# A change to a kernel

A Trainium2 kernel in raw Bass. Each change is traced through the code before it is run; then its result is given, and at the end why.

## The inputs

From the reference program:

~~~python
D_MODEL = 1024
BATCH = 1
SEQ = 256
DEPTH = 2
N_MIXERS = 3
CHUNK = 64
D_FF = 2816
LN_EPS = 1e-5
NORM_EPS = 1e-6
DN_ALPHA = (2 * DEPTH) ** 0.25
DN_BETA = (8 * DEPTH) ** -0.25
GLA_HEADS = 4
GLA_DK = D_MODEL // (2 * GLA_HEADS)
GLA_DV = D_MODEL // GLA_HEADS
GLA_KEY = GLA_HEADS * GLA_DK
GLA_VAL = GLA_HEADS * GLA_DV
GLA_RANK = 16
GLA_TAU = 16.0
GLA_SPLITS = (GLA_KEY, GLA_KEY, GLA_VAL, GLA_VAL, GLA_RANK)
RET_HEADS = 4
RET_DK = D_MODEL // RET_HEADS
RET_DV = 2 * D_MODEL // RET_HEADS
RET_KEY = RET_HEADS * RET_DK
RET_VAL = RET_HEADS * RET_DV
RET_SPLITS = (RET_KEY, RET_KEY, RET_VAL, RET_VAL)
ROPE_BASE = 10000.0
SSD_INNER = 2 * D_MODEL
SSD_HEADDIM = 64
SSD_HEADS = SSD_INNER // SSD_HEADDIM
SSD_GROUPS = 4
SSD_HPG = SSD_HEADS // SSD_GROUPS
SSD_STATE = 128
SSD_CONV = 4
SSD_CONV_DIM = SSD_INNER + 2 * SSD_GROUPS * SSD_STATE
SSD_SPLITS = (SSD_INNER, SSD_CONV_DIM, SSD_HEADS)
N_LAYERS_A = len(range(0, DEPTH, N_MIXERS))
DEPTH_2 = 1
HEAD_DIM = 64
def setup_inputs(seed=0):
    out = dict(first_inputs(seed))
    for name, value in second_inputs(seed + 1).items():
        if name != "x":
            out[name + "_2"] = value
    return out
def setup_inputs(seed=0):
    import zlib
    import numpy as np
    out = dict(_drawn_inputs(seed))
    spreads = {}
    factors = {'gla_b_gate': 5.616,
     'gla_norm_g': 8.0,
     'ret_norm_g': 24.624,
     'b_forget_2': 64.0,
     'ln1_b_2': 2.925,
     'ln2_b_2': 2.869}
    for name, (base, spread) in spreads.items():
        noise = np.random.default_rng([zlib.crc32(name.encode()), seed]).standard_normal(out[name].shape)
        drawn = base * np.exp(spread * noise) if base else spread * noise
        out[name] = __import__('jax').numpy.asarray(drawn.astype(out[name].dtype))
    for name, factor in factors.items():
        out[name] = (out[name] * factor).astype(out[name].dtype)
    return out
~~~

## The kernel

This version passes the check below. Parts that the changes do not touch are left out, as marked.

~~~python
from contextlib import ExitStack
import concourse.bass as bass
import numpy as np
from concourse import mybir
F32 = mybir.dt.float32
F32R = mybir.dt.float32r
U32 = mybir.dt.uint32
ALU = mybir.AluOpType
ACT = mybir.ActivationFunctionType
AX_X = mybir.AxisListType.X
P = 128
D = 1024
# ... lines 13 to 16 left out
TILE = 2048
POOL_COLS = 1024
LAST_COLS = 256
RING = 3
ROW_START = 24
D_FF = 2816
FFN_STEPS = D_FF // 256
GLA_HEADS, GLA_DK, GLA_DV, GLA_RANK, GLA_TAU = 4, 128, 256, 16, 16.0
CHUNK = 64
RET_HEADS, RET_DK, RET_DV = 4, 256, 512
HEADS, HEAD_DIM = 8, 64
IDX_HEADS = 16
TOPK = 64
SMALL = 96
FF2 = 4096
FF2_STEPS = FF2 // 512
ALPHA = 4.0 ** 0.25
ALPHA_2 = 2.0 ** 0.25
LN_EPS, NORM_EPS = 1e-5, 1e-6
NEG = -3.0e38
TAKEN = -3.4e38
CAUSAL = P + TOK
FFN_TILES = 3 * FFN_STEPS
GLA_UNITS, RET_UNITS, SEC_UNITS = 6, 12, 11
N_FFN0 = 0
N_GLA = N_FFN0 + FFN_TILES
N_GLA_OUT = N_GLA + 2 * GLA_UNITS
N_FFN1 = N_GLA_OUT + 4
N_FFN2 = N_FFN1 + FFN_TILES
N_RET = N_FFN2 + FFN_TILES
N_RET_OUT = N_RET + 2 * RET_UNITS
N_FFN3 = N_RET_OUT + 8
N_SEC = N_FFN3 + FFN_TILES
N_MERGE = N_SEC + 2 * SEC_UNITS
# ... lines 51 to 56 stand in the diff
    with ctx:
        def sb(name, shape, dt=F32, where=ctx):
            return where.enter_context(nc.sbuf_tensor(name, shape, dt))
        def sem(name):
            return ctx.enter_context(nc.semaphore(name))
        row_sum = sb("row_sum", [P, 2 * TB])
        minus_mean = sb("minus_mean", [P, TB])
        scaled_mean = sb("scaled_mean", [P, TB, 2])
        moment = sb("moment", [P, TB, 4])
        ln_rstd = sb("ln_rstd", [P, TB])
        stats = sb("stats", [P, 8, 6])
        mv = sb("mean_var", [P, 8, 2])
        rstd = sb("rstd", [P, 8])
        minus_half = sb("minus_half", [P, 8])
        g_bg = sb("gla_b_gate", [P, GLA_HEADS])
        g_ss = sb("gla_sumsq", [P, 8])
        a_pick = sb("att_pick", [P, P], F32R)
        a_bf = sb("att_b_forget", [P, HEADS], F32)
        a_top = sb("att_top8", [P, 8], F32)
        a_max = sb("att_max", [P, 2, TB, HEADS], F32)
        a_sum = sb("att_sum", [P, TB, HEADS], F32)
        sb("to_a_row", [P, ROW_START])
        w_hi = sb("weights_hi", [P, RING, TILE], F32R)
        w_lo = sb("weights_lo", [P, RING, TILE], F32R)
        raw = sb("weights_raw", [P, RING, TILE])
        x_both = sb("operand", [P, KC, 2, TOK], F32R)
        x_hi, x_lo = x_both[:, :, 0, :], x_both[:, :, 1, :]
        xn = sb("normalised", [P, TB, D])
# ... lines 85 to 183 left out
            gated = a_v[:, 1]
            merged = xn
        weight_loaded = [sem(f"weight_loaded{i}") for i in range(RING)]
        hi_split = sem("hi_split")
        piece_hi = sem("piece_hi")
        piece_split = sem("piece_split")
        lo_split = sem("lo_split")
        weights_used = sem("weights_used")
        pair_free = [sem("pair_free0"), sem("pair_free1")]
        x_loaded, ident_loaded = [sem("x_loaded0"), sem("x_loaded1")], sem("ident_loaded")
        warm_ready = sem("warm_ready")
        chunks_loaded = [sem(f"chunks_loaded{g}") for g in range(KC // 2)]
        quarter_loaded, half_loaded = [sem(f"quarter_loaded{k}") for k in range(3)], sem("half_loaded")
        x_hi_done, x_hi_rest, x_lo_done = sem("x_hi_done"), sem("x_hi_rest"), sem("x_lo_done")
        first_hi, first_lo = sem("first_hi"), sem("first_lo")
        consts_loaded = sem("consts_loaded")
        acc_ready = sem("acc_ready")
        evacuated, mean_ready = sem("evacuated"), sem("mean_ready")
        last_centred, last_scaled, last_done = sem("last_centred"), sem("last_scaled"), sem("last_done")
        half_moment, surplus_ready = [sem(f"half_moment{b}") for b in range(2)], sem("surplus_ready")
        var_ready, rstd_ready = sem("var_ready"), sem("rstd_ready")
        xn_ready, resid_ready = sem("xn_ready"), sem("resid_ready")
        rows_loaded = sem("rows_loaded")
        turned, turned_hi, operand_ready = sem("turned"), sem("turned_hi"), sem("operand_ready")
        silu_done, hid_done = sem("silu_done"), sem("hid_done")
        against_lo_copied, gate_summed, up_summed = sem("against_lo_copied"), sem("gate_summed"), sem("up_summed")
        hid_turned, hid_hi_done, hid_ready = sem("hid_turned"), sem("hid_hi_done"), sem("hid_ready")
        gla_half, gv_split, gs_hi, gs_split = sem("gla_half"), sem("gv_split"), sem("gs_hi"), sem("gs_split")
# ... lines 212 to 217 stand in the diff
        exp_ready, dec_ready = sem("exp_ready"), sem("dec_ready")
        gs_ready, gs_masked = sem("gs_ready"), sem("gs_masked")
        gla_o = sem("gla_o")
        ss_ready, gate_ready, mixed = sem("ss_ready"), sem("gate_ready"), sem("mixed")
        rot_ready, rope_done = sem("rot_ready"), sem("rope_done")
        rs_ready, rs_decayed = sem("rs_ready"), sem("rs_decayed")
        rs_hi, rs_split, v_split = sem("rs_hi"), sem("rs_split"), sem("v_split")
        ret_o, ret_normed = sem("ret_o"), sem("ret_normed")
        unit_copied = sem("unit_copied")
        small_ready, small_copied = sem("small_ready"), sem("small_copied")
        small_turned, wf_copied, ki_doubled = sem("small_turned"), sem("wf_copied"), sem("ki_doubled")
        tail_hi_done, tail_ready = sem("tail_hi_done"), sem("tail_ready")
        dots_ready, relu_done, dots_used = sem("dots_ready"), sem("relu_done"), sem("dots_used")
        lf_exp, lf_ln, lf_ready, cum_f, cT_copied = sem("lf_exp"), sem("lf_ln"), sem("lf_ready"), sem("cum_f"), sem("cT_copied")
        pick_copied, cT_split = sem("pick_copied"), sem("cT_split")
        lf_in = sem("lf_in")
        logits_ready, max_ready, exp_done = sem("logits_ready"), sem("max_ready"), sem("exp_done")
        weight_ready, p_ready = sem("weight_ready"), sem("p_ready")
        p_turned, pt_act, pt_dve = sem("p_turned"), sem("pt_act"), sem("pt_dve")
        o_ready, o_hi_done, o_done = sem("o_ready"), sem("o_hi_done"), sem("o_done")
        sb_z, sb_masked, sb_ln, sb_l, sb_hi, sb_lo, sb_later, sb_t, sb_exp, sums_copied = (
            sem(n) for n in ("sb_z", "sb_masked", "sb_ln", "sb_l", "sb_hi", "sb_lo", "sb_later", "sb_t", "sb_exp", "sums_copied"))
        sig_done, up_used, merged_ready = sem("sig_done"), sem("up_used"), sem("merged_ready")
        pairs = [work[:, 0:2, :], work[:, 2:4, :]]
        quarter_pair = [pairs[0], pairs[0], pairs[1], pairs[0]]
        ret_hi = lambda c: r_hi2[:, c:c + 2, :] if c < KC else x_hi[:, c - KC:c - KC + 2, :]
        block_acc = lambda tb: acc[:, 2 * tb:2 * tb + 2, :]
        slot_of = lambda n: n % RING
# ... lines 246 to 271 left out
        def _(sp):
# ... lines 273 to 276 left out
            def load_quarter(k):
                sp.dma_start(raw[:, 0, k * NCOL:(k + 1) * NCOL], first_tile[k]).then_inc(quarter_loaded[k] if k < 3 else weight_loaded[0], 16)
# ... lines 279 to 284 left out
            sp.dma_start(raw[:, 1, 0:D], second_tile[0]).then_inc(half_loaded, 16)
            load_chunks(3)
            sp.dma_start(raw[:, 1, D:], second_tile[1]).then_inc(weight_loaded[1], 16)
            sp.dma_start(raw[:, 2, :], io["weights"][2]).then_inc(weight_loaded[2], 16)
            sp.dma_start(ident, io["constants"][:, 0, :]).then_inc(ident_loaded, 16)
            rounds = (N_TILES - RING) // RING
            with sp.Fori(0, rounds) as i:
                for n in range(RING, 2 * RING):
                    src = io["weights"][bass.ds(sp.snap(i * RING + n), 1)].rearrange("a p n -> (a p) n")
                    sp.wait_ge(lo_split, i * RING + (n - RING + 1))
                    sp.dma_start(raw[:, n % RING, :], src).then_inc(weight_loaded[n % RING], 16)
            for n in range(RING * (rounds + 1), N_TILES):
                sp.wait_ge(lo_split, n - RING + 1)
                sp.dma_start(raw[:, n % RING, :], io["weights"][n]).then_inc(weight_loaded[n % RING], 16)
# ... lines 299 to 307 left out
        def _(pool):
# ... lines 309 to 312 left out
                pool.wait_ge(pool_step, step[0])
            powers = [0]
            def inverse_root(out, n, var=None, scale=1.0, eps=0.0):
                powers[0] += 1
                pool.wait_ge(var_ready, powers[0])
                if var is not None:
                    link(nc.gpsimd.tensor_scalar(out, var, scale, eps, ALU.mult, ALU.add))
                nc.gpsimd.tensor_tensor(out, out, minus_half[:, 0:n], ALU.pow).then_inc(rstd_ready, 1)
            link(nc.gpsimd.memset(minus_half[:, :], -0.5))
            def split_lo_piece(n, ln):
                s = slot_of(n)
                pool.wait_ge(piece_hi, ln)
                nc.gpsimd.tensor_tensor(w_lo[:, s, 0:POOL_COLS], raw[:, s, 0:POOL_COLS], w_hi[:, s, 0:POOL_COLS].bitcast(F32),
                                        ALU.subtract).then_inc(piece_split, 1)
            def load_rows(ln):
                for j in range(2):
                    pool.dma_start(ln_rows[:, j, :], io["ln_rows"][2 * (ln - 1) + j:2 * (ln - 1) + j + 1, :]
                                   .to_broadcast([P, D])).then_inc(rows_loaded, 16)
            def residual(tb, alpha):
                nc.gpsimd.tensor_scalar(resid[:, tb, :], xn[:, tb, :], alpha, 0.0, ALU.mult, ALU.add).then_inc(resid_ready, 1)
            def layer_norm(ln):
                for tb in range(TB):
                    inverse_root(ln_rstd[:, tb:tb + 1], 1)
                    if ln < 8 and tb == 0:
                        pool.wait_ge(xn_ready, 4 * (ln - 1) + 2)
                        split_lo_piece(LAYER_STARTS[ln] + 1, ln)
                if ln < 8:
                    pool.wait_ge(xn_ready, 4 * ln)
                    for tb in range(TB):
                        residual(tb, ALPHA if ln < 6 else ALPHA_2)
                    load_rows(ln + 1)
            pool.wait_ge(x_lo_done, KC // 2)
            for tb in range(TB):
                pool.wait_ge(lo_split, 4 * tb + 8)
                pool.dma_start(xn[:, tb, :], io["x"][tb]).then_inc(x_loaded[tb], 16)
# ... lines 348 to 360 stand in the diff
                    pool.wait_ge(rot_ready, 2 * u + j + 1)
                    head = 2 * (u % 2) + j
                    qk = r_qk[:, u // 2, 2 * head:2 * head + 2, :]
                    by_cos, by_sin = r_rot[:, j, 0], r_rot[:, j, 1]
                    nc.gpsimd.tensor_tensor(qk[:, 0, :], by_cos[:, 0, :], by_sin[:, 1, :], ALU.subtract)
                    nc.gpsimd.tensor_tensor(qk[:, 1, :], by_sin[:, 0, :], by_cos[:, 1, :], ALU.add).then_inc(rope_done, 1)
            pool.wait_ge(ret_loaded, 32)
            def head_gain(h):
                pool.wait_ge(unit_copied, 3 + h)
                for tb in range(TB):
                    cols = slice(h * RET_DV, (h + 1) * RET_DV)
                    last = nc.gpsimd.tensor_tensor(r_g[:, tb, cols], r_g[:, tb, cols], r_gain, ALU.mult)
                last.then_inc(gate_ready, 1)
            head_gain(0)
            inverse_root(rstd[:, 0:4], 4, mv[:, 0:4, 1], 1.0, NORM_EPS)
            head_gain(1)
            inverse_root(rstd[:, 4:8], 4, mv[:, 4:8, 1], 1.0, NORM_EPS)
# ... lines 378 to 383 stand in the diff
                    pool.wait_ge(weight_ready, 3 * br + g + 1)
                    for h in heads:
                        p = a_p[:, h, block_cols(tb)]
                        last = nc.gpsimd.tensor_scalar(p, p, a_sum[:, tb, h:h + 1], 0.0, ALU.mult, ALU.add)
                    last.then_inc(p_ready, 1)
            layer_norm(7)
            layer_norm(8)
            pool.wait_ge(last_scaled, 1)
            nc.gpsimd.tensor_tensor(xn[:, 1, D - LAST_COLS:], squares[:, 0:LAST_COLS], ln_rows[:, 1, D - LAST_COLS:], ALU.add).then_inc(last_done, 1)
        @block.scalar
        def _(act):
            step = [0]
            def link(ins):
                step[0] += 1
                ins.then_inc(act_step, 1)
                act.wait_ge(act_step, step[0])
            def split_hi(n, i=0, first_piece=False):
                if n >= N_TILES:
                    return
                s = slot_of(n)
                act.wait_ge(weight_loaded[s], i * 16 + 16 * (n // RING + 1))
                if n >= RING:
                    act.wait_ge(weights_used, i * RING + (n - RING + 1))
                if first_piece:
                    nc.scalar.activation(w_hi[:, s, 0:POOL_COLS], raw[:, s, 0:POOL_COLS], ACT.Copy).then_inc(piece_hi, 1)
                whole = slice(POOL_COLS if first_piece else 0, 2 * D)
                nc.scalar.activation(w_hi[:, s, whole], raw[:, s, whole], ACT.Copy).then_inc(hi_split, 1)
            def turn_hi(what, hi, banks, swap=0):
                for b in banks:
                    act.wait_ge(turned, turns[what] + b + 1)
                    nc.scalar.activation(hi[:, 2 * b:2 * b + 2, :], two(work[:, (b + swap) % 4, :]), ACT.Copy).then_inc(turned_hi, 1)
            def rows_hi(what, tb, banks, which=(0, 1)):
                for b in which:
                    act.wait_ge(turned, turns[what] + 2 * tb + b + 1)
                    nc.scalar.activation(x_hi[:, 4 * b:4 * b + 4, tb * P:(tb + 1) * P],
                                         banks[:, b, :].rearrange("p (c t) -> p c t", c=4),
                                         ACT.Copy).then_inc(turned_hi, 1)
            def layer_norm(ln, end):
                for tb in range(TB):
                    act.wait_ge(mean_ready, 2 * (ln - 1) + tb + 1)
                    for b in range(2):
                        cols = slice(b * NCOL, (b + 1) * NCOL)
                        act.wait_ge(evacuated, 4 * (ln - 1) + 2 * tb + b + 1)
                        nc.scalar.activation(squares[:, cols], acc[:, 2 * tb + b, :], ACT.Square, bias=scaled_mean[:, tb, b:b + 1],
                                             scale=D ** -0.5, accum_out=moment[:, tb, b:b + 1]).then_inc(half_moment[b], 1)
                    act.wait_ge(half_moment[1], 2 * (ln - 1) + tb + 1)
                    act.wait_ge(surplus_ready, 2 * (ln - 1) + tb + 1)
                    nc.scalar.activation(ln_rstd[:, tb:tb + 1], moment[:, tb, 3:4], ACT.Identity, bias=moment[:, tb, 1:2],
                                         scale=-1.0).then_inc(var_ready, 1)
                    if ln == 8 and tb == 1:
                        act.wait_ge(last_centred, 1)
                        act.wait_ge(rstd_ready, 2 * 8 + 2 + 2)
                        nc.scalar.activation(squares[:, 0:LAST_COLS], acc[:, 3, NCOL - LAST_COLS:], ACT.Copy,
                                             scale=ln_rstd[:, 1:2]).then_inc(last_scaled, 1)
                    if ln == 8:
                        continue
                    if tb == 0 and ln != 2:
                        split_hi(end)
                    if tb == 0 and ln == 2:
                        split_hi(end + 1, first_piece=True)
                    if tb == 1:
                        split_hi(end + 2)
                    rows_hi(f"ln{ln}", tb, block_acc(tb))
                    if tb == 0 and ln != 2:
                        split_hi(end + 1, first_piece=True)
            def ffn(n0, f):
                j0 = f * FFN_STEPS
# ... lines 451 to 456 stand in the diff
                silu(n0, pairs[0][:, :, 0:TOK])
                split_hi(n0 + 4)
                act.wait_ge(hid_turned, f + 1)
                hidden_hi(j0, 0, two(acc[:, 3, :]))
                def last_step(j, n):
                    split_hi(n + 2)
                    against_lo_half(f"ffn{f}", 0, n, pairs[0], gate_up[:, 0:2, :])
                    act.wait_ge(last_gate_summed, f + 1)
                    nc.scalar.activation(silu_g[:, :, :], gate_up[:, 0:2, :], ACT.Silu).then_inc(silu_done, 1)
                    split_hi(n + 3)
                    split_hi(n + 4)
                    act.wait_ge(hid_done, j0 + j + 1)
                    hidden_hi(j0 + j, j % 3, hid[:, 0:2, :])
                def summed_step(j, i=0):
                    ahead = n0 + (3 * j + 1 if j > 1 else 5)
# ... lines 472 to 477 stand in the diff
                    act.wait_ge(gate_summed, i * 3 + summed_before(f, j) + 1)
                    nc.scalar.activation(silu_g[:, :, :], gate_up[:, 0:2, :], ACT.Silu).then_inc(silu_done, 1)
                    act.wait_ge(hid_done, i * 3 + j0 + j + 1)
                    hidden_hi(j0 + j, j % 3, hid[:, 0:2, :], i)
                    split_hi(ahead + 1, 3 * i)
                for j in range(1, 4):
                    summed_step(j)
                with act.Fori(0, 2) as i:
                    for j in range(4, 7):
                        summed_step(j, i)
                last_step(10, n0 + 28)
            def against_lo_half(what, half, n, banks, out, scale=1.0):
                if half:
                    act.wait_ge(weights_used, n + 2)
                else:
                    act.wait_ge(half_ready, half_value(what))
                nc.scalar.activation(out, against_lo(banks), ACT.Copy, scale=scale).then_inc(wide_copied, 1)
            def unit(n, u, out, func=ACT.Copy, scale=1.0):
                split_hi(n + 3)
                act.wait_ge(weights_used, n + 2)
                src = pairs[u % 2]
                ins = nc.scalar.activation(out, src, func, scale=scale)
                ins.then_inc(pair_free[u % 2], 1)
                split_hi(n + 4)
            def quarter_hi_first(n, k):
                cols = slice(k * NCOL, (k + 1) * NCOL)
                act.wait_ge((half_loaded if k < 2 else weight_loaded[1]) if n else quarter_loaded[k] if k < 3 else weight_loaded[0], 16)
                nc.scalar.activation(w_hi[:, n, cols], raw[:, n, cols], ACT.Copy).then_inc(first_hi if k < 3 else hi_split, 1)
            def x_hi_first(g):
                act.wait_ge(chunks_loaded[g], 16)
                nc.scalar.activation(x_hi[:, 2 * g:2 * g + 2, :], x_raw[:, 2 * g:2 * g + 2, :], ACT.Copy).then_inc(x_hi_rest, 1)
# ... lines 509 to 515 left out
            ffn(N_FFN0, 0)
# ... lines 517 to 523 left out
            nc.scalar.activation(g_tail_parts[:, :, :], g_tail[:, :, :], ACT.Copy).then_inc(tail_hi_done, 1)
            unit(n, 0, g_v[:, :, 0:512])
            act.wait_ge(low_ready, 1)
            nc.scalar.activation(g_low[:, :], acc[:, 0, 0:TOK], ACT.Copy).then_inc(low_copied, 1)
# ... lines 528 to 536 left out
            nc.scalar.activation(k_far, k_far, ACT.Exp, scale=1.0 / GLA_TAU)
            nc.scalar.activation(q_far, g_cum[:, :, P:TOK], ACT.Exp, scale=1.0 / GLA_TAU)
            nc.scalar.activation(g_up[:, :, :], g_mid[:, :, :], ACT.Exp, scale=1.0 / GLA_TAU)
            nc.scalar.activation(g_dn[:, :, :], g_mid[:, :, :], ACT.Exp, scale=-1.0 / GLA_TAU).then_inc(exp_ready, 1)
# ... lines 541 to 544 left out
            for tb in range(TB):
                act.wait_ge(gs_masked, tb + 1)
                nc.scalar.activation(g_s_hi[:, tb, :], g_s[:, tb].rearrange("p h i -> p (h i)"), ACT.Copy).then_inc(gs_hi, 1)
            act.wait_ge(gs_ready, TB + 1)
            nc.scalar.activation(g_s_hi[:, TB, :], acc[:, 0, :], ACT.Copy).then_inc(gs_hi, 1)
            def gained_hi(tb, b):
                act.wait_ge(turned, turns["gla"] + 2 * b + tb + 1)
                for half in range(2):
                    last = nc.scalar.activation(x_hi[:, 4 * b + half:4 * b + 4:2, tb * P:(tb + 1) * P],
                                                pairs[b][:, tb, :].rearrange("p (c t) -> p c t", c=4)[:, half::2, :],
                                                ACT.Copy, scale=g_gain[:, half:half + 1])
                last.then_inc(turned_hi, 1)
            def gate_copied(u):
                act.wait_ge(pair_free[u % 2], u // 2 + 1)
                act.sem_inc(unit_copied, 1)
            def square_sums(tb):
# ... lines 561 to 565 left out
                act.sem_inc(var_ready, 1)
# ... lines 567 to 583 left out
            layer_norm(2, N_FFN1)
            ffn(N_FFN1, 1)
            layer_norm(3, N_FFN2)
            ffn(N_FFN2, 2)
# ... lines 588 to 601 left out
            for u in range(5, 8):
                unit(n, u, r_v[:, :, (u - 4) * 512:(u - 3) * 512])
                n += 2
                if u == 6:
                    act.wait_ge(rs_decayed, RET_HEADS)
                    nc.scalar.activation(s_hi, r_s, ACT.Copy).then_inc(rs_hi, 1)
            def quarter_hi(h):
                for b in range(2):
                    act.wait_ge(turned, turns["ret"] + 2 * h + b + 1)
                    nc.scalar.activation(ret_hi(4 * h + 2 * b), two(quarter_pair[h][:, b, :]), ACT.Copy).then_inc(turned_hi, 1)
            for u in range(8, 12):
# ... lines 613 to 618 left out
                act.sem_inc(unit_copied, 1)
# ... lines 620 to 626 left out
            layer_norm(5, N_FFN3)
            ffn(N_FFN3, 3)
# ... lines 629 to 634 left out
            def part(u, out, scale=1.0, mid=None):
# ... lines 636 to 639 left out
                nc.scalar.activation(out, pairs[u % 2], ACT.Copy, scale=scale).then_inc(pair_free[u % 2], 1)
            def halves(u, banks, out, scale=1.0, mid=None, late=None):
                against_lo_half(f"sec{u}", 0, n + 2 * u, banks[0], out[:, 0:2, :], scale)
# ... lines 643 to 647 left out
                against_lo_half(f"sec{u}", 1, n + 2 * u, banks[1], out[:, 2:4, :], scale)
# ... lines 649 to 654 left out
            def copy_sums():
                act.wait_ge(cum_f, 1)
                nc.scalar.activation(a_c[:, :, :], acc[:, 1, 0:TB * HEADS].rearrange("p (t h) -> p t h", t=TB), ACT.Copy)
                nc.scalar.activation(a_cT[:, 0, :], acc[0:HEAD_DIM + HEADS, 0, 0:TOK], ACT.Copy, scale=-1.0).then_inc(cT_copied, 1)
# ... lines 659 to 665 left out
            def pt_copy(br, heads):
                for h in heads:
                    act.wait_ge(p_turned, 8 * br + h + 1)
                    nc.scalar.activation(a_pt[:, h, :], acc[:, h % 4, 0:CAUSAL], ACT.Copy).then_inc(pt_act, 1)
            def out_hi(br):
                act.wait_ge(o_ready, br + 1)
                nc.scalar.activation(as_pair(a_oh[:, 4 * br:4 * br + 4, :]), acc[:, 0:2, :], ACT.Copy).then_inc(o_hi_done, 1)
# ... lines 673 to 676 left out
            def stick_small(r):
                rows = slice(4 * r, 4 * r + 4)
                link(nc.scalar.activation(a_pt[:, rows, :], a_pt[:, rows, :], ACT.Exp, scale=-1.0))
# ... lines 680 to 682 left out
            def stick_hi(r):
# ... lines 684 to 686 left out
                nc.scalar.activation(l_hi[:, :, :], a_p[:, 4 * r:4 * r + 4, :], ACT.Copy).then_inc(sb_hi, 1)
# ... lines 688 to 691 left out
            def gate(j):
# ... lines 693 to 700 left out
                act.sem_inc(sig_done, 1)
            act.wait_ge(att_loaded, 64)
            nc.scalar.activation(a_pick[:, :], ident, ACT.Copy).then_inc(pick_copied, 1)
            act.wait_ge(consts_loaded, 16)
            nc.scalar.activation(sums_r[:, :, :], cst[:, 2:4, :], ACT.Copy).then_inc(sums_copied, 1)
            nc.scalar.activation(a_tail_hi[:, :, :], a_tail[:, :, :], ACT.Copy).then_inc(tail_hi_done, 1)
# ... lines 707 to 710 left out
            nc.scalar.activation(a_ki[0:rows, :], acc[0:rows, 0, 0:TOK], ACT.Copy).then_inc(small_copied, 1)
            def copy_small():
                act.wait_ge(small_turned, 1)
                nc.scalar.activation(a_wf[:, :, :], acc[:, 1, 0:64].rearrange("p (t c) -> p t c", t=TB)[:, :, 0:24],
                                     ACT.Copy).then_inc(wf_copied, 1)
# ... lines 716 to 793 left out
            def hidden2_hi(slot, src):
                nc.scalar.activation(hid_hi[:, 4 * slot:4 * slot + 4, :].rearrange("p (a b) t -> p a (b t)", a=2), src,
                                     ACT.Copy).then_inc(hid_hi_done, 1)
            def ff2_step(s, i=0):
# ... lines 798 to 802 left out
                for at, banks in wide_halves(s):
                    nc.scalar.activation(gate_up[:, at:at + 2, :], against_lo(banks), ACT.Copy).then_inc(against_lo_copied, 1)
# ... lines 805 to 819 left out
        def _(dve):
# ... lines 821 to 827 left out
            def split_lo(n, i=0):
                if n >= N_TILES:
                    return
                s = slot_of(n)
                dve.wait_ge(hi_split, i * RING + (n + 1))
                nc.vector.tensor_tensor(w_lo[:, s, :], raw[:, s, :], w_hi[:, s, :].bitcast(F32),
                                        ALU.subtract).then_inc(lo_split, 1)
# ... lines 835 to 846 left out
            def layer_norm(ln, end, scale):
                dve.wait_ge(rows_loaded, 32 * ln)
                def evacuate(tb, b):
# ... lines 850 to 854 left out
                    nc.vector.scalar_tensor_tensor(
                        out=acc[:, 2 * tb + b, :], in0=acc[:, 2 * tb + b, :], scalar=scale, in1=resid[:, tb, cols],
                        op0=ALU.mult, op1=ALU.add, accum_out=sums).then_inc(evacuated, 1)
                    if b == 0:
                        dve.wait_ge(evacuated, 4 * (ln - 1) + 2 * tb + 1)
                        nc.vector.tensor_scalar(scaled_mean[:, tb, 0:1], sums, -2 * D ** -1.5, (LN_EPS / NCOL) ** 0.5, ALU.mult, ALU.add)
                        nc.vector.tensor_scalar(scaled_mean[:, tb, 1:2], sums, -2 * D ** -1.5, None, ALU.mult).then_inc(mean_ready, 1)
                for tb in range(TB):
# ... lines 863 to 873 left out
                    mean_done = mark(nc.vector.tensor_scalar(minus_mean[:, tb:tb + 1], sums[0], sums[1], -1.0 / D, ALU.add, ALU.mult))
# ... lines 875 to 877 left out
                    def centre(b):
                        return mark(nc.vector.scalar_tensor_tensor(
                            out=acc[:, 2 * tb + b, :], in0=acc[:, 2 * tb + b, :], scalar=minus_mean[:, tb:tb + 1],
                            in1=ln_rows[:, 0, b * NCOL:(b + 1) * NCOL], op0=ALU.add, op1=ALU.mult))
                    def normalise(b):
                        width = NCOL - LAST_COLS if (ln, tb, b) == (8, 1, 1) else NCOL
                        cols = slice(b * NCOL, b * NCOL + width)
                        nc.vector.scalar_tensor_tensor(
                            out=xn[:, tb, cols], in0=acc[:, 2 * tb + b, 0:width], scalar=ln_rstd[:, tb:tb + 1],
                            in1=ln_rows[:, 1, cols], op0=ALU.mult, op1=ALU.add).then_inc(xn_ready, 1)
                    def split_lo_rest(cols):
                        s = slot_of(end + 1)
                        return nc.vector.tensor_tensor(w_lo[:, s, cols], raw[:, s, cols], w_hi[:, s, cols].bitcast(F32), ALU.subtract)
# ... lines 891 to 904 left out
                    if ln == 8 and tb == 1:
                        dve.sem_inc(last_centred, 1)
# ... lines 907 to 909 left out
                    if ln < 8 and tb == 1:
                        dve.wait_ge(hi_split, end + 2)
                        dve.wait_ge(piece_split, ln)
                        split_lo_rest(slice(POOL_COLS + (NCOL if held else 0), TILE)).then_inc(lo_split, 1)
# ... lines 914 to 927 left out
            count = [0]
            def sum_half(what, half, banks, out, scale=1.0):
                dve.wait_ge(wide_copied, copied_value(what, half))
                return nc.vector.scalar_tensor_tensor(out=out, in0=against_hi(banks), scalar=scale, in1=out, op0=ALU.mult, op1=ALU.add)
            def ffn(n0, f):
                j0 = f * FFN_STEPS
                def hidden(j, up, i=0):
                    dve.wait_ge(silu_done, i * 3 + j + 1)
                    nc.vector.tensor_tensor(hid[:, 0:2, :], silu_g[:, :, :], up, ALU.mult).then_inc(hid_done, 1)
                def hidden_lo(j, slot, src, i=0):
                    dve.wait_ge(hid_hi_done, i * 3 + j + 1)
                    nc.vector.tensor_tensor(hid_lo[:, 2 * slot:2 * slot + 2, :], src,
                                            hid_hi[:, 2 * slot:2 * slot + 2, :].bitcast(F32),
                                            ALU.subtract).then_inc(hid_ready, 1)
                split_lo(n0 + 3)
                hidden(j0, pairs[0][:, :, TOK:2 * TOK])
                split_lo(n0 + 4)
                hidden_lo(j0, 0, two(acc[:, 3, :]))
                def last_step(j, n):
                    split_lo(n + 2)
                    sum_half(f"ffn{f}", 0, pairs[0], gate_up[:, 0:2, :]).then_inc(last_gate_summed, 1)
                    split_lo(n + 3)
                    dve.wait_ge(hid_ready, j0 + j)
                    dve.wait_ge(weights_used, n + 2)
                    hidden(j0 + j, two(pairs[1][:, 0, :]))
                    split_lo(n + 4)
                    hidden_lo(j0 + j, j % 3, hid[:, 0:2, :])
                def summed_step(j, i=0):
# ... lines 956 to 962 stand in the diff
                                                ALU.add).then_inc(up_summed if at else gate_summed, 1)
                    dve.wait_ge(hid_ready, i * 3 + j0 + j)
# ... lines 965 to 970 stand in the diff
                with dve.Fori(0, 2) as i:
                    for j in range(4, 7):
                        summed_step(j, i)
                last_step(10, n0 + 28)
            def quarter_lo_first(n, k):
                cols = slice(k * NCOL, (k + 1) * NCOL)
                dve.wait_ge(first_hi if k < 3 else hi_split, 3 * n + k + 1 if k < 3 else n + 1)
                nc.vector.tensor_tensor(w_lo[:, n, cols], raw[:, n, cols], w_hi[:, n, cols].bitcast(F32),
                                        ALU.subtract).then_inc(first_lo if k < 3 else lo_split, 1)
            def x_lo_first(g):
                part = lambda t: t[:, 2 * g:2 * g + 2, :]
                if g < 2:
                    dve.wait_ge(chunks_loaded[g], 16)
                    nc.vector.tensor_copy(part(x_hi), part(x_raw)).then_inc(x_hi_done, 1)
                    dve.wait_ge(x_hi_done, g + 1)
                else:
                    dve.wait_ge(x_hi_rest, g - 1)
                nc.vector.tensor_tensor(part(x_lo), part(x_raw), part(x_hi).bitcast(F32), ALU.subtract).then_inc(x_lo_done, 1)
            nc.vector.memset(squares[:, 0:P], 1.0).then_inc(warm_ready, 1)
            x_lo_first(0)
            quarter_lo_first(0, 0)
            x_lo_first(1)
            for k in range(1, 4):
                quarter_lo_first(0, k)
            for k in range(4):
                if k % 2 == 0:
                    x_lo_first(2 + k // 2)
                quarter_lo_first(1, k)
            split_lo(2)
            ffn(N_FFN0, 0)
# ... lines 1001 to 1014 left out
            def gla_sum(u, half, banks, t, scale, done):
                sum_half(f"gla{u}", half, banks, t[:, 2 * half:2 * half + 2, :], scale).then_inc(done, 1)
# ... lines 1017 to 1022 left out
            for h in range(GLA_HEADS):
                last = nc.vector.tensor_scalar(g_z[:, h, :], acc[:, h, 0:TOK], g_bg[:, h:h + 1], None, ALU.add)
# ... lines 1025 to 1032 left out
            for h in range(GLA_HEADS):
                last = nc.vector.tensor_tensor_scan(g_cum[:, h, :], block_keep, g_z[:, h, :], 0.0, ALU.mult, ALU.add)
# ... lines 1035 to 1106 left out
            layer_norm(2, N_FFN1, 1.0)
            ffn(N_FFN1, 1)
            layer_norm(3, N_FFN2, 0.5)
            ffn(N_FFN2, 2)
# ... lines 1111 to 1156 left out
            def normed_output(tb):
# ... lines 1158 to 1165 left out
                dve.sem_inc(ret_normed, 1)
# ... lines 1167 to 1200 left out
            layer_norm(5, N_FFN3, 1.0)
            ffn(N_FFN3, 3)
# ... lines 1203 to 1205 left out
            def index_scores(p):
# ... lines 1207 to 1211 left out
                for b in range(2):
                    for i in range(per):
# ... lines 1214 to 1217 left out
                        else:
                            link(nc.vector.scalar_tensor_tensor(out=score, in0=src, scalar=a_wf[:, tb, h:h + 1],
                                                                in1=score, op0=ALU.mult, op1=ALU.add))
                dve.sem_inc(dots_used, 1)
# ... lines 1222 to 1226 left out
            def logits(br, g):
                tb, heads = groups[g]
                cols, width = block_cols(tb), TOK if tb else P
                if br == 0:
                    for h in heads:
                        last = nc.vector.scalar_tensor_tensor(
                            out=a_p[:, h, cols], in0=negdist[:, cols], scalar=2.0 ** -(h + 1), in1=a_sc[:, 0, cols],
                            op0=ALU.mult, op1=ALU.add)
                    link(last)
                dve.wait_ge(logits_ready, 3 * br + g + 1)
                for h in heads:
                    b, i = h % 2, (h - heads[0]) // 2
                    src = acc[:, 2 * ((g + br) % 2) + b, i * width:(i + 1) * width]
                    last = nc.vector.tensor_tensor_reduce(
                        out=a_p[:, h, cols], in0=src, in1=a_p[:, h, cols] if br == 0 else causal[:, cols],
                        scale=1.0, scalar=-3.4e38, op0=ALU.add, op1=ALU.max, accum_out=a_max[:, 0, tb, h:h + 1])
# ... lines 1243 to 1248 left out
                link(nc.vector.tensor_tensor(a_max[:, 0, tb, hs], a_max[:, 0, tb, hs], a_c[:, tb, hs], ALU.add))
# ... lines 1250 to 1265 left out
            def stick_mask(r):
                dve.wait_ge(sb_z, r + 1)
                nc.vector.tensor_tensor(a_p[:, 4 * r:4 * r + 4, :], z, strict4, ALU.add).then_inc(sb_masked, 1)
# ... lines 1269 to 1280 left out
            def stick_sum(r):
                dve.wait_ge(sb_later, r + 1)
                rows = slice(4 * r, 4 * r + 4)
                nc.vector.tensor_tensor(a_p[:, rows, :], a_pt[:, rows, :], z, ALU.add).then_inc(sb_t, 1)
            def gate_product(j):
# ... lines 1286 to 1291 left out
                dve.sem_inc(up_used, 1)
                dve.sem_inc(pair_free[u % 2], 1)
                if b:
                    link(nc.vector.tensor_tensor(dst, dst, gated, ALU.add))
                if b == 2:
                    dve.sem_inc(merged_ready, 1)
            tail_lo(a_tail_lo, a_tail, a_tail_hi, 2)
            def halves(u, half, out, scale=1.0):
                order = (1, 0) if u < 8 else (0, 1)
                sum_half(f"sec{u}", half, pairs[order[half]], out[:, 2 * half:2 * half + 2, :], scale).then_inc(pair_free[order[half]], 1)
# ... lines 1302 to 1305 left out
            link(nc.vector.tensor_tensor(a_lf[:, 0], a_wf[:, :, IDX_HEADS:],
                                         a_bf[:, :].rearrange("p (t h) -> p t h", t=1).to_broadcast([P, TB, HEADS]), ALU.add))
# ... lines 1308 to 1331 left out
            link(nc.vector.tensor_tensor(a_sc[:, 0, :], a_sc[:, 0, :], causal, ALU.add))
# ... lines 1333 to 1421 left out
            def summed_square(s, i=0):
                for part, (at, banks) in enumerate(wide_halves(s)):
                    dve.wait_ge(against_lo_copied, i * 6 + 2 * (summed_before(4, 1) + s - 1) + part + 1)
                    nc.vector.tensor_tensor(gate_up[:, at:at + 2, :], against_hi(banks), gate_up[:, at:at + 2, :],
                                            ALU.add).then_inc(up_summed if at else gate_summed, 1)
# ... lines 1427 to 1454 left out
        def _(pe):
# ... lines 1456 to 1474 left out
            def first_unit(n, out, what, turn_second):
                for tb in range(TB):
                    t = slice(tb * P, (tb + 1) * P)
                    for s in range(2):
                        slot = slot_of(n + s)
# ... lines 1480 to 1492 left out
                        def hi_by_lo(last):
                            pe.wait_ge(lo_split, n + s + 1)
                            for c, cols in chunks:
                                ins = mm(out[:, tb, :], x_hi[:, c, t], w_lo[:, slot, cols], start=False,
# ... lines 1497 to 1511 left out
            def tokens_unit(n, out, i=0, between={}):
                for s in range(2):
                    slot = slot_of(n + s)
                    for k in range(4):
# ... lines 1516 to 1518 left out
                        if k == 0:
                            pe.wait_ge(lo_split, i + (n + s + 1))
                        cols = slice(k * NCOL, (k + 1) * NCOL)
                        for tb in range(TB):
                            t = slice(tb * P, (tb + 1) * P)
                            last = three(out[:, tb, :], x_hi[:, c, t], x_lo[:, c, t], w_hi[:, slot, cols], w_lo[:, slot, cols],
                                         c == 0, c == KC - 1)
                    last.then_inc(weights_used, 1)
            def features_unit(n, out, i=0, between={}):
                for s in range(2):
                    slot = slot_of(n + s)
                    pe.wait_ge(lo_split, i + (n + s + 1))
                    for k in range(4):
# ... lines 1532 to 1534 left out
                        for b in range(4):
                            cols = slice(k * NCOL + b * P, k * NCOL + (b + 1) * P)
                            last = three(out[:, b // 2, (b % 2) * TOK:(b % 2 + 1) * TOK], w_hi[:, slot, cols], w_lo[:, slot, cols],
                                         x_hi[:, c, :], x_lo[:, c, :], c == 0 and b % 2 == 0, c == KC - 1)
                    last.then_inc(weights_used, 1)
            def features_both(n, banks, i=0, between=None):
                for s in range(2):
                    slot = slot_of(n + s)
# ... lines 1543 to 1549 left out
                    pe.wait_ge(lo_split, i + (n + s + 1))
                    for c, b, cols in blocks:
                        last = mm(banks[b // 2][:, b % 2, 0:TOK], w_lo[:, slot, cols], x_hi[:, c, :],
                                  start=False, stop=c == KC - 1, skip_group_check=True)
                    last.then_inc(weights_used, 1)
            def features_halves(n, banks, before, what, plain_second=False, between={}):
                for half in range(2):
                    before[half]()
                    plain = half and plain_second
                    for s in range(2):
                        slot, at = slot_of(n + s), 2 * (2 * half + s)
# ... lines 1561 to 1564 left out
                        if plain:
                            for c, b, cols in blocks:
                                last = three(banks[1][:, 0, b * TOK:(b + 1) * TOK], w_hi[:, slot, cols], w_lo[:, slot, cols],
                                             x_hi[:, c, :], x_lo[:, c, :], c == 0 and b == 0, c == KC - 1)
                        else:
# ... lines 1570 to 1576 left out
                            if not half:
                                pe.wait_ge(lo_split, n + s + 1)
                            for c, b, cols in blocks:
                                last = mm(banks[half][:, b, 0:TOK], w_lo[:, slot, cols], x_hi[:, c, :],
# ... lines 1581 to 1585 left out
            def first_down(n, chunks, blocks, summed):
                slot = slot_of(n)
                pe.wait_ge(lo_split, n + 1)
                for second, tb in enumerate(blocks):
# ... lines 1590 to 1592 left out
                    for k, c in enumerate(chunks):
                        for half in range(2):
                            cols = slice(k * D + half * NCOL, k * D + (half + 1) * NCOL)
                            last = three(acc[:, 2 * tb + half, :], hid_hi[:, c, t], hid_lo[:, c, t], w_hi[:, slot, cols],
                                         w_lo[:, slot, cols], k == 0, False)
                last.then_inc(weights_used, 1)
            def down(n, h_hi, h_lo, chunks, first, final, i=0, ready=None):
                slot = slot_of(n)
                pe.wait_ge(lo_split, i + (n + 1))
                for k, c in enumerate(chunks):
                    if ready is not None:
                        pe.wait_ge(operand_ready, ready + c // 2 + 1)
                    for tb in range(TB):
                        t = slice(tb * P, (tb + 1) * P)
                        for half in range(2):
                            cols = slice(k * D + half * NCOL, k * D + (half + 1) * NCOL)
                            last = three(acc[:, 2 * tb + half, :], h_hi[:, c, t], h_lo[:, c, t], w_hi[:, slot, cols],
                                         w_lo[:, slot, cols], first and k == 0, final and k == len(chunks) - 1)
                last.then_inc(weights_used, 1)
            def block_product(n, ready, value, chunks, first=False, final=None, hooks={}):
                tiles = len(chunks) // 2
                for tb in range(TB):
# ... lines 1615 to 1619 left out
                    for j, (s, k, half) in enumerate(order):
                        slot = slot_of(n + s)
                        if j == 0 or s > max(at[0] for at in order[:j]):
                            pe.wait_ge(lo_split, n + s + 1)
# ... lines 1624 to 1631 left out
                        last = three(acc[:, 2 * tb + half, :], h_hi[:, c, t], h_lo[:, c, t], w_hi[:, slot, cols],
                                     w_lo[:, slot, cols], first and s == 0 and k == 0,
# ... lines 1634 to 1680 left out
            def opening_unit(out):
# ... lines 1682 to 1693 left out
                def hi_by_lo(n, k):
                    pe.wait_ge(first_lo if k < 3 else lo_split, 3 * n + k + 1 if k < 3 else n + 1)
                    return products(n, k, x_hi, w_lo, stop=(n, k) == (1, 3))
# ... lines 1697 to 1709 left out
            ffn(N_FFN0, 0)
# ... lines 1711 to 1772 left out
            normed_unit(N_FFN1, pairs[0], 2)
            ffn(N_FFN1, 1)
            normed_unit(N_FFN2, pairs[0], 3)
            ffn(N_FFN2, 2)
# ... lines 1777 to 1844 left out
            normed_unit(N_FFN3, pairs[0], 5)
            ffn(N_FFN3, 3)
# ... lines 1847 to 1952 left out
            def merge_unit(j, between={}):
# ... lines 1954 to 1960 left out
                slot = slot_of(m)
                pe.wait_ge(lo_split, m + 1)
                for k in range(4):
# ... lines 1964 to 1966 left out
                    for tb in range(TB):
                        t = slice(tb * P, (tb + 1) * P)
                        last = three(out[:, tb, :], a_oh[:, 4 * b + k, t], a_ol[:, 4 * b + k, t],
                                     w_hi[:, slot, cols], w_lo[:, slot, cols], k == 0, k == 3)
# ... lines 1971 to 2125 left out
    before = np.where(np.concatenate([i[:, None] < t[None, :], i[:, None] < i[None, :]], 1), 0.0, NEG)
# ... lines 2127 to 2163 left out
~~~

## The check

Each version is built for the chip and then run in the instruction-level simulator with its race detector on. The run must end, and the outputs must be finite and agree with the reference within bounds. A version can fail by a data race, a semaphore race, a deadlock, NaN or inf, wrong values, a read of memory that it has not written, or a refusal by the build. The simulator fills memory that was never written with NaN and refuses most reads of bytes that still belong to an earlier tile. The race detector takes semaphore waits and drains, with what follows from them, as order. Queue order serves between TensorE's matmuls and transposes, except in the row-tile case below; on another engine it does not order a compute instruction's write after an earlier compute instruction's read, whatever the distance. It also counts as data races, when nothing orders them, two engines on one PSUM bank and 32-partition quadrant, reads included; two matmuls from different row tiles of one tiling mode into one bank and quadrant; and two Pool instructions in which different Q7 cores both read or both write the same 16 partitions, the cores being counted from each operand's start partition. A wait on an engine's compute instruction covers its earlier compute instructions. Most reads of SBUF or PSUM bytes last written under another tensor's name are refused, padding included.

## Change 1, to the kernel above

~~~diff
--- before.py
+++ after.py
@@ -51,6 +51,7 @@
 N_SEC_OUT = N_MERGE + 18
 N_FF2 = N_SEC_OUT + 4
 N_TILES = N_FF2 + 4 * FF2_STEPS
+ADDED_STEP = 3
 LAYER_STARTS = (N_FFN0, N_GLA, N_FFN1, N_FFN2, N_RET, N_FFN3, N_SEC, N_FF2, N_TILES)
 def build(nc, io):
     ctx = ExitStack()
@@ -212,6 +213,7 @@
         half_ready, wide_copied, last_gate_summed = sem("half_ready"), sem("wide_copied"), sem("last_gate_summed")
         dve_step, pool_step, act_step = sem("dve_step"), sem("pool_step"), sem("act_step")
         out_stored = sem("out_stored")
+        minus_hi_ready, lo_added = sem("minus_hi_ready"), sem("lo_added")
         gla_loaded, ret_loaded, att_loaded = sem("gla_loaded"), sem("ret_loaded"), sem("att_loaded")
         low_ready, low_copied, z_ready = sem("low_ready"), sem("low_copied"), sem("z_ready")
         naz_ready, ln1p_ready, cum_ready = sem("naz_ready"), sem("ln1p_ready"), sem("cum_ready")
@@ -348,13 +350,21 @@
             for tb in range(TB):
                 pool.wait_ge(x_loaded[tb], 16)
                 residual(tb, ALPHA)
+            def add_raw(f):
+                n = (N_FFN0, N_FFN1, N_FFN2, N_FFN3)[f] + 3 * ADDED_STEP + 1
+                s = slot_of(n)
+                pool.wait_ge(minus_hi_ready, f + 1)
+                pool.dma_start(w_lo[:, s, :], raw[:, s, :], accum_op=ALU.add).then_inc(lo_added, 16)
             load_rows(1)
             pool.dma_start(cst[:, 1:, :], io["constants"][:, 1:, :]).then_inc(consts_loaded, 16)
+            add_raw(0)
             layer_norm(1)
             inverse_root(rstd[:, 0:4], 4, g_ss[:, 0:4], 1.0 / GLA_DV, NORM_EPS)
             inverse_root(rstd[:, 4:8], 4, g_ss[:, 4:8], 1.0 / GLA_DV, NORM_EPS)
             layer_norm(2)
+            add_raw(1)
             layer_norm(3)
+            add_raw(2)
             layer_norm(4)
             for u in range(4):
                 for j in range(2):
@@ -378,6 +388,7 @@
             head_gain(2)
             head_gain(3)
             layer_norm(5)
+            add_raw(3)
             layer_norm(6)
             for br in range(2):
                 for g, (tb, heads) in enumerate(groups):
@@ -451,6 +462,9 @@
                 def silu(n, gate, i=0):
                     act.wait_ge(weights_used, i * 9 + n + 2)
                     nc.scalar.activation(silu_g[:, :, :], gate, ACT.Silu).then_inc(silu_done, 1)
+                def minus_hi(n):
+                    s = slot_of(n)
+                    nc.scalar.activation(w_lo[:, s, :], raw[:, s, :], ACT.Copy, scale=-1.0).then_inc(minus_hi_ready, 1)
                 def hidden_hi(j, slot, src, i=0):
                     nc.scalar.activation(hid_hi[:, 2 * slot:2 * slot + 2, :], src, ACT.Copy).then_inc(hid_hi_done, 1)
                 split_hi(n0 + 3)
@@ -472,6 +486,8 @@
                     if j > 2:
                         split_hi(ahead - 1, 3 * i)
                     split_hi(ahead, 3 * i)
+                    if j == ADDED_STEP:
+                        minus_hi(ahead)
                     act.wait_ge(weights_used, i * 9 + ahead - 1)
                     for at, banks in halves_of(j):
                         nc.scalar.activation(gate_up[:, at:at + 2, :], against_lo(banks), ACT.Copy).then_inc(against_lo_copied, 1)
@@ -956,7 +972,8 @@
                     ahead = n0 + (3 * j + 1 if j > 1 else 5)
                     if j > 2:
                         split_lo(ahead - 1, 3 * i)
-                    split_lo(ahead, 3 * i)
+                    if j != ADDED_STEP:
+                        split_lo(ahead, 3 * i)
                     for part, (at, banks) in enumerate(halves_of(j)):
                         dve.wait_ge(against_lo_copied, i * 6 + 2 * summed_before(f, j) + part + 1)
                         nc.vector.tensor_tensor(gate_up[:, at:at + 2, :], against_hi(banks), gate_up[:, at:at + 2, :],
@@ -965,6 +982,9 @@
                     dve.wait_ge(up_summed, i * 3 + summed_before(f, j) + 1)
                     hidden(j0 + j, gate_up[:, 2:4, :], i)
                     hidden_lo(j0 + j, j % 3, hid[:, 0:2, :], i)
+                    if j == ADDED_STEP:
+                        dve.wait_ge(lo_added, 16 * (f + 1))
+                        dve.sem_inc(lo_split, 1)
                     split_lo(ahead + 1, 3 * i)
                 for j in range(1, 4):
                     summed_step(j)
~~~

### Trace

1. The hunks, in order.
 - Hunk 1: constant `ADDED_STEP = 3`.
 - Hunk 2: semaphores `minus_hi_ready`, `lo_added`.
 - Hunk 3: Pool function `add_raw(f)`, an accumulating DMA from `raw[:, s, :]` onto `w_lo[:, s, :]`, `lo_added` +16. It is called with f = 0 after the constants load, then with 1 and 2 after `layer_norm(2)` and `layer_norm(3)`.
 - Hunk 4: `add_raw(3)` after `layer_norm(5)`.
 - Hunk 5: ACT function `minus_hi(n)`, writing `w_lo` slot s from `raw` with scale -1, `minus_hi_ready` +1.
 - Hunk 6: ACT calls it at step 3, after `split_hi(ahead)`.
 - Hunk 7: DVE drops `split_lo(ahead)` at step 3.
 - Hunk 8: DVE waits `lo_added` and does `dve.sem_inc(lo_split, 1)` after `hidden_lo` of step 3.

2. Tile indices. For j = 3, `ahead = n0 + (3 * j + 1 if j > 1 else 5)` is n0+10, and `n = ... + 3 * ADDED_STEP + 1` is also n0+10. For f = 0 that is tile 10, slot 1. Both engines name the same slot. The looped steps are j = 4..6, so step 3 is always a Python step with i = 0, once per ffn. `minus_hi_ready` reaches f+1 and `lo_added` reaches 16(f+1), matching the waits.

3. Arithmetic. ACT writes `-raw` into an F32R tensor. Rounding is symmetric in sign, so this is -w_hi. Adding `raw` gives raw - w_hi, the value that DVE's subtract gave. Is the DMA legal? The source is F32 and the destination F32R, which counts as a cast. The Trainium skill's DMA page allows cast and accumulate only from GpSimd, and the DMA is issued there. Whether both combine in one DMA is not stated. The shape is 128 partitions by 2048 contiguous elements on both sides, and each destination element is named once. No refusal follows from this.

4. Is `w_lo` slot 1 free when ACT writes it? Its last reader is PE on tile 7. `split_hi(10)` executes `act.wait_ge(weights_used, i * RING + (n - RING + 1))` = 8, so tile 7's matmuls are finished. The last writer was DVE's split of tile 7, which PE had waited for through `lo_split`. ACT's read of `raw` follows `weight_loaded`. These accesses are ordered.

5. Is the DMA ordered with its neighbours? It waits `minus_hi_ready`, attached to the ACT write. DVE waits for the full 16(f+1) before it raises `lo_split` on behalf of tile 10. PE reads tile 10's `w_lo` after `lo_split` >= 11, and SP reloads slot 1 with tile 13 after `lo_split` >= 11. One accumulate is in flight at a time, and each ffn's DMA is fully waited for by DVE before the next. No race shows here.

6. Does the later `lo_split` increment stall step 3 itself? On ACT, step 3 waits `weights_used` >= ahead-1 = 9, meaning tiles 0..8. DVE's halves of step 3 need products from tiles 7 and 8. `split_lo(ahead - 1)` = tile 9 is still done at the top of the step. Nothing printed in `summed_step(3)` needs tile 10's lo part. ACT's `split_hi(11)` needs tile 11 loaded, which needs `lo_split` >= 9, and that is met. Inside ACT, DVE and PE the move closes.

7. Pool remains: does it reach `add_raw(0)` before DVE needs it? The lines in front of it are:
 `pool.wait_ge(x_lo_done, KC // 2)`
 `for tb in range(TB): pool.wait_ge(lo_split, 4 * tb + 8)` and then `pool.dma_start(xn[:, tb, :], ...)`.
 TB is 2: `block_acc` and the two `x_loaded` semaphores use two token blocks, and `TOK` is 256 with P = 128. The waits are therefore `lo_split` >= 8 and `lo_split` >= 12. Then come `x_loaded`, `residual`, `load_rows(1)`, the constants DMA, and only then `add_raw(0)`. So Pool starts the accumulate only after `lo_split` is 12.

8. Count of `lo_split` on DVE for f = 0:
 - Opening: `quarter_lo_first(0, 3)` gives 1 and `quarter_lo_first(1, 3)` gives 2, since k < 3 goes to `first_lo`. `split_lo(2)` gives 3.
 - `ffn(0, 0)` head: `split_lo(3)` and `split_lo(4)` give 5.
 - j = 1, ahead 5: `split_lo(5)` and `split_lo(6)` give 7.
 - j = 2, ahead 7: `split_lo(7)` and `split_lo(8)` give 9. Pool's first wait, 8, passes.
 - j = 3, ahead 10: `split_lo(9)` gives 10. `split_lo(10)` is skipped.
 Then comes `dve.wait_ge(lo_added, 16 * (f + 1))` with `lo_split` at 10. The increments to 11 and 12 are the `sem_inc` and `split_lo(11)`, both behind that wait.

9. Could another engine supply the missing two? The printed increments of `lo_split` are in `split_lo`, `quarter_lo_first`, the end of `layer_norm` and the new `sem_inc`, all in DVE's program. `split_lo_piece` on Pool increments `piece_split`, and it too comes later. The per-tile use `pe.wait_ge(lo_split, n + 1)` requires one increment per tile, so no unseen line can raise it to 12 before tiles 10 and 11 are split. Could DVE's wait pass early? `lo_added` is incremented only by `add_raw`. Could Pool's DMA be issued past its own wait? A DMA's semaphore waits happen on the issuing sequencer before dispatch, and the wait on 12 stands before it in Pool's program.

10. The cycle is therefore closed. DVE at step 3 of the first ffn waits `lo_added` >= 16. That comes from Pool's `add_raw(0)`, behind `lo_split` >= 12, and that comes from DVE behind its own wait. In the old code `split_lo(10)` and `split_lo(11)` ran with no Pool involvement and gave 11 and 12. The others then stop too: PE wants `lo_split` 11 for tile 10, and SP wants 11 for tile 13.

11. The later calls, briefly. `add_raw(1)` follows `layer_norm(2)` on Pool, whose last action is `load_rows(3)` after `xn_ready` 8, before ffn 1 reaches step 3. Calls 2 and 3 are placed similarly, after norms 3 and 5. No Pool wait on a later tile count stands between them, so only f = 0 has the cycle.

12. Weighing. The sole doubt before the hang is the builder's view of an accumulating F32 to F32R DMA, and nothing supports a refusal. The accesses at tile 10 are ordered, and no race is met before step 3. The wait cycle between DVE and Pool exists on every schedule, since it is fixed by program order and counts. The forecast is a hang in the first ffn.

Verdict before the run: it deadlocks (chance of passing: 3 in 100).

### Result

The version deadlocked.

~~~text
DeadlockException: Deadlock detected!
simulate(): machine quiescent with 37 timeline(s) still parked — deadlock:
  core 0 I-11536: parked on SemWait { wait: SyncWait { sync_type: semaphore, id: 106, ant_name: Some("lo_split"), wait_mode: sem_ge_reg, wait_value: None, wait_reg: Some("SP_tmp_80") }, receive_overhead_ns: 0 }
  core 0 I-120: parked on SemWait { wait: SyncWait { sync_type: semaphore, id: 106, ant_name: Some("lo_split"), wait_mode: sem_ge_imm, wait_value: Some(12), wait_reg: None }, receive_overhead_ns: 8 }
  core 0 I-2091: parked on SemWait { wait: SyncWait { sync_type: semaphore, id: 165, ant_name: Some("lo_added"), wait_mode: sem_ge_imm, wait_value: Some(16), wait_reg: None }, receive_overhead_ns: 11 }
  core 0 I-415: parked on SemWait { wait: SyncWait { sync_type: semaphore, id: 101, ant_name: Some("weight_loaded1"), wait_mode: sem_ge_reg, wait_value: None, wait_reg: Some("Activation_tmp_404") }, receive_overhead_ns: 4 }
  core 0 I-4456: parked on SemWait { wait: SyncWait { sync_type: semaphore, id: 106, ant_name: Some("lo_split"), wait_mode: sem_ge_reg, wait_value: None, wait_reg: Some("PE_tmp_4436") }, receive_overhead_ns: 29 }
[cut]
~~~

## Trying a fix

Step 10 of the trace found this fault. The parked waits match it: I-2091 on `lo_added` for 16 is DVE's, and I-120 on `lo_split` for 12 is Pool's second wait before the `xn` loads. The repair must put `add_raw(0)` ahead of that wait. The message is cut.

~~~diff
--- before.py
+++ after.py
@@ -344,5 +344,11 @@
                         residual(tb, ALPHA if ln < 6 else ALPHA_2)
                     load_rows(ln + 1)
+            def add_raw(f):
+                n = (N_FFN0, N_FFN1, N_FFN2, N_FFN3)[f] + 3 * ADDED_STEP + 1
+                s = slot_of(n)
+                pool.wait_ge(minus_hi_ready, f + 1)
+                pool.dma_start(w_lo[:, s, :], raw[:, s, :], accum_op=ALU.add).then_inc(lo_added, 16)
             pool.wait_ge(x_lo_done, KC // 2)
+            add_raw(0)
             for tb in range(TB):
                 pool.wait_ge(lo_split, 4 * tb + 8)
@@ -351,12 +357,6 @@
                 pool.wait_ge(x_loaded[tb], 16)
                 residual(tb, ALPHA)
-            def add_raw(f):
-                n = (N_FFN0, N_FFN1, N_FFN2, N_FFN3)[f] + 3 * ADDED_STEP + 1
-                s = slot_of(n)
-                pool.wait_ge(minus_hi_ready, f + 1)
-                pool.dma_start(w_lo[:, s, :], raw[:, s, :], accum_op=ALU.add).then_inc(lo_added, 16)
             load_rows(1)
             pool.dma_start(cst[:, 1:, :], io["constants"][:, 1:, :]).then_inc(consts_loaded, 16)
-            add_raw(0)
             layer_norm(1)
             inverse_root(rstd[:, 0:4], 4, g_ss[:, 0:4], 1.0 / GLA_DV, NORM_EPS)
~~~

Pool now reaches `add_raw(0)` behind only `x_lo_done` and `minus_hi_ready`, both raised without Pool. DVE then passes `lo_added` 16, raises `lo_split` to 11 and 12, and Pool's later waits pass. The `x` loads start later, but their printed consumers belong to the first norm. All counts stay as they were. The remaining risk is the accumulate into F32R, whose rounding or race treatment the hang hid; the build at least accepted it. Chance of passing: 82 in 100.

The patched version passed the check.

The run confirms that the hang is gone and the check accepts the accumulating DMA; the patched version was not run on a chip. The patch cures the fault but orders more than needed: the first `xn` load now also waits for ACT's step 3. "Must" is too strong: by count, waiting for 10 would also break the cycle. "Behind only" omits Pool's own `link(nc.gpsimd.memset(minus_half[:, :], -0.5))`. Calls 1 to 3 need no mending.

## Why change 1 failed

The deciding rule comes from the code: a wait must not stand in front of the work that its increment depends on. Before the change these lines were safe because DVE's splits of tiles 10 and 11 needed nothing from Pool. A chip would hang too, because each sequencer meets its waits in program order (not run).

The trace in hindsight. The forecast before the first run was right. Steps 7 to 10 decided it, and they hold.

Step 3 left open whether one DMA may both cast and accumulate. The failing program reached the simulator and the patched version keeps the same DMA and passes, so the check accepts it; that settles nothing about the chip. Step 5's ordering of the `w_lo` accesses and step 11's view of calls 1 to 3 are supported by the patched version, which leaves them as they were. Step 7 inferred TB = 2 from `block_acc` and the two `x_loaded` semaphores, since its definition is left out; the printed wait of 12 fits. The trace named no second fault.

To carry over. When part of a counted stream of work moves to another engine, list every wait that stands before the new work in that engine's program, and check that each value can be reached without the increment that now depends on that work.
